# A change to a kernel

A Trainium2 kernel in raw Bass. Each change is traced through the code before it is run; then its result is given, and at the end why.

## The inputs

From the reference program:

~~~python
D_MODEL = 1024
BATCH = 1
SEQ = 256
DEPTH = 1
NSA_WIDTH = D_MODEL // 2
POOL_WIDTH = D_MODEL // 4
SGU_WIDTH = D_MODEL // 4
MIX_WIDTH = NSA_WIDTH + POOL_WIDTH + SGU_WIDTH
NSA_HEADS = 8
NSA_KV_GROUPS = 2
HEADS_PER_GROUP = NSA_HEADS // NSA_KV_GROUPS
HEAD_DIM = NSA_WIDTH // NSA_HEADS
KV_WIDTH = NSA_KV_GROUPS * HEAD_DIM
GATE_WIDTH = NSA_HEADS * 3
CMP_STRIDE = 16
CMP_LEN = 2 * CMP_STRIDE
CMP_HIDDEN = 2 * HEAD_DIM
SEL_BLOCK = 64
SEL_TOPK = 16
N_LOCAL_SEL = 2
SEL_RATIO = SEL_BLOCK // CMP_STRIDE
SEL_AGG = (1.0, 2.0, 2.0, 2.0, 1.0)
FORCE_SCORE = 1e9
WINDOW = 512
Q_BLOCK = 128
REL_BUCKETS = 32
REL_MAX_DIST = 1024
POOL_WINDOWS = (2, 4, 8, 16)
POOL_GROUPS = len(POOL_WINDOWS)
POOL_CH = POOL_WIDTH // POOL_GROUPS
SGU_GROUPS = 4
SGU_CH = SGU_WIDTH // SGU_GROUPS
SGU_CHUNK = 128
IN_WIDTHS = (NSA_WIDTH, KV_WIDTH, KV_WIDTH, KV_WIDTH, KV_WIDTH, KV_WIDTH, KV_WIDTH,
             GATE_WIDTH, POOL_WIDTH, SGU_WIDTH, SGU_WIDTH)
MEM_LEN = 256
def setup_inputs(seed=0):
    out = dict(first_inputs(seed))
    for name, value in second_inputs(seed + 1).items():
        if name != "x":
            out[name + "_2"] = value
    return out
def setup_inputs(seed=0):
    import zlib
    import numpy as np
    out = dict(_drawn_inputs(seed))
    spreads = {}
    factors = {'cmp_b1': 8.0,
     'cmp_b2': 8.0,
     'sgu_norm_b': 8.0,
     'conv_b': 6.794,
     'norm_mix_2': 5.807,
     'gdn_norm_2': 8.0,
     'dsa_q_norm_2': 8.0,
     'dsa_k_norm_2': 8.0,
     'conv_dw_b_2': 8.0,
     'conv_ln_g_2': 64.0,
     'conv_ln_b_2': 43.938,
     'norm_mem_2': 8.0,
     'norm_cross_2': 8.0,
     'xa_q_norm_2': 8.0,
     'xa_k_norm_2': 8.0,
     'norm_mlp_2': 15.185}
    for name, (base, spread) in spreads.items():
        noise = np.random.default_rng([zlib.crc32(name.encode()), seed]).standard_normal(out[name].shape)
        drawn = base * np.exp(spread * noise) if base else spread * noise
        out[name] = __import__('jax').numpy.asarray(drawn.astype(out[name].dtype))
    for name, factor in factors.items():
        out[name] = (out[name] * factor).astype(out[name].dtype)
    return out
~~~

## The kernel

This version passes the check below. Parts that the changes do not touch are left out, as marked.

~~~python
from contextlib import ExitStack
import numpy as np
import concourse.bass as bass
from concourse import mybir
F32 = mybir.dt.float32
F32R = mybir.dt.float32r
ALU = mybir.AluOpType
ACT = mybir.ActivationFunctionType
AX = mybir.AxisListType.X
P = 128
SEQ = 256
TT = SEQ // P
D = 1024
# ... lines 14 to 18 left out
GROUPS = 2
HG = HEADS // GROUPS
HEAD_ORDER = tuple(g * HG + i for i in range(HG) for g in range(GROUPS))
DK = 64
# ... lines 23 to 33 left out
GDN_HEADS = 4
CHUNK = 64
NCHUNK = SEQ // CHUNK
# ... lines 37 to 40 left out
XA_HEADS = 4
# ... lines 42 to 51 left out
def columns(spec):
    at, out = 0, {}
    for name, width in spec:
        out[name] = (at, at + width)
        at += width
    return out, at
# ... lines 58 to 65 left out
CON, NCON = columns([
    ("ident", 128), ("neg_half", 8), ("eps", 8), ("root_scale", 1), ("root_bias", 1), ("pick_col", 16),
# ... lines 68 to 74 left out
def shape_constants():
# ... lines 76 to 81 left out
    same = row // CHUNK == col // CHUNK
    put("ident", np.eye(P))
# ... lines 84 to 100 left out
    put("chunk_keep", np.tile((t % CHUNK != 0).astype(np.float32), (4, 1)))
# ... lines 102 to 114 left out
SPLIT_PRODUCTS = ("mk", "mv", "out", "mq", "wo", "up", "down", "qkv", "z", "out2", "xq", "xwo", "m1", "m2")
# ... lines 116 to 124 left out
def plan():
    tiles = []
# ... lines 127 to 129 left out
    tiles.extend((n,) for n in ("q0", "q1", "bias_row", "kcvc", "kskw", "vsvw", "gates", "pool", "u", "v", "cmp_h", "cmp_kv"))
# ... lines 131 to 146 left out
    tiles.extend((n,) for n in ("ug0", "ug1", "cq", "ck", "abw", "ab", "dq", "dqi", "dk"))
    tiles.append(("qkv", 0))
# ... lines 149 to 152 left out
    norm("mem2")
    tiles.extend((("xk", 0), ("row_sum", "l")))
    tiles.extend(("dl", t, par) for t in range(TT) for par in range(2))
    tiles.extend((("ln_var",), ("xk", 1)))
    tiles.extend(("row_all", "l", i) for i in range(4))
    tiles.extend((("cols",), ("dr", 0), ("dr", 1), ("br", 0), ("br", 1), ("row_sum", "xk")))
    tiles.extend((n, t) for n in ("kA", "vA", "kk", "qk") for t in range(TT))
    tiles.extend(("dpT", t, par) for t in range(TT) for par in range(2))
    tiles.append(("do",))
    tiles.extend(("row_all", "xk", i) for i in range(2))
    for level in range(LEVELS):
        for kind in ("y", "d", "dT"):
            if kind == "y" or level and (kind, level) != ("d", LEVELS - 1):
                tiles.extend((kind, level, t) for t in range(TT))
    tiles.extend((n, t) for n in ("gu", "gw") for t in range(TT))
# ... lines 168 to 176 stand in the diff
    tiles.extend(("xs", t, hp) for t in range(TT) for hp in range(2))
    tiles.extend(("xpT", t, hp) for t in range(TT) for hp in range(2))
    tiles.extend(("xo", c) for c in range(2))
    norm("mlp")
    tiles.extend(("m1", j) for j in range(MLP_UNITS))
    units = ["q0", "q1", "kcvc", "kskw", "vsvw", "gates", "pool", "u", "v", "cmp_w1k", "cmp_w1v"]
    for product in ("mk", "mv", "out", "mq", "wo"):
        units += [(product, c) for c in (MIX_ORDER if product == "out" else range(4))]
    for j in range(FFN_PAIRS + DOWN_LAG):
        if j < FFN_PAIRS:
            units.append(("up", j))
        if j >= DOWN_LAG and j % 2 == 1:
            units.append(("down", (j - DOWN_LAG) // 2))
    units += ["ug0", "ug1", "cq", "ck", "ab"] + [("qkv", i) for i in range(6)] + [("z", 0), ("z", 1)]
    units += [("xk", 0), ("xk", 1), ("xv", 0), ("xv", 1)] + [("out2", i) for i in MIX_ORDER]
    units += [("xq", 0), ("xq", 1), ("xwo", 0), ("xwo", 1)]
    for j in range(MLP_UNITS + MLP_LAG):
        if j < MLP_UNITS:
            units.append(("m1", j))
        if j >= MLP_LAG:
            units.append(("m2", j - MLP_LAG))
    fills = []
    for product in ("mv", "o", "out", "wo", "down", "xv", "out2", "xwo", "m2"):
        fills += [(product, i) for i in range(2 if product in ("o", "xv") else 4)]
    return tiles, units, fills
def block_kernel(nc, a, out):
    ctx = ExitStack()
    with ctx:
        def sb(name, shape):
            return ctx.enter_context(nc.sbuf_tensor(name, shape, F32))
        def sem(name):
            return ctx.enter_context(nc.semaphore(name))
# ... lines 209 to 219 left out
        with nc.sbuf_tensor("arena", [P, ARENA], F32) as arena:
# ... lines 221 to 227 left out
        bias_rows_dram = nc.dram_tensor("bias_rows_scratch", [HEADS, DIST_COLS], F32, kind="Internal").ap()
# ... lines 229 to 232 left out
        def cut(at, *shape):
            n = int(np.prod(shape))
            assert at + n <= ARENA
            v = arena[:, at:at + n]
            if len(shape) == 1:
                return v
            names = "abcd"[:len(shape)]
            return v.rearrange(f"p ({' '.join(names)}) -> p {' '.join(names)}", **dict(zip(names, shape)))
        def cut_split(at, *shape):
            n = int(np.prod(shape))
            assert at >= SPLIT_AT and at + n <= ARENA
            names = "abcd"[:len(shape)]
            return split[:, at - SPLIT_AT:at - SPLIT_AT + n].rearrange(
# ... lines 246 to 249 left out
        ident = conc("ident")
        gains = parc("gains").rearrange("p (s k) -> p s k", k=KD)
        tiles, units, fills = plan()
# ... lines 253 to 255 left out
        tile_full = sem("tile_full")
# ... lines 257 to 267 left out
        def reader(name):
            return tile_read[TILE[name] % NB]
        def acc(name):
            return accs[FILL[name] % 4]
        def acc_filled(name):
            return acc_full, FILL[name] + 1
# ... lines 274 to 302 left out
        last_down = SPLIT[("down", FFN_PAIRS // 2 - 1)]
# ... lines 304 to 353 left out
        row_roots = {tag: sem(f"row_roots_{tag}") for tag in ("l", "xk", "o")}
        scaled_o = sem("gdn_o_scaled")
        level_masked = sem("level_masked")
        first_invT = sem("first_invT_ready")
        xq_squares = sem("xq_squares_ready")
        mem2_in = sem("mem2_in")
        tap3 = sem("gdn_last_tap")
        silu_done = sem("gdn_silu_done")
        idx_sum = sem("index_scores_summed")
        idx_causal = sem("index_scores_causal")
        picked = sem("topk_picked")
        dmask_ready = sem("dsa_mask_ready")
        d_max = sem("dsa_neg_max")
        d_exp = sem("dsa_exp_done")
        d_weighed = sem("dsa_probs_weighed")
        softplus_ln = sem("softplus_ln_ready")
# ... lines 370 to 375 stand in the diff
        kb_ready = sem("kb_ready")
        qe_ready = sem("qe_ready")
        v_news = sem("v_new_ready")
        conv_out = sem("conv31_done")
        conv_out_low = sem("conv31_first_half_done")
        conv_sq_ready = sem("ln_squares_ready")
        conv_norm = sem("ln_normed")
        conv_mix = sem("conv_mix_ready")
        x_max = sem("cross_neg_max")
        x_weighed = sem("cross_probs_weighed")
        relu_sq = sem("mlp_squared")
        relu_high = sem("mlp_square_high")
        mix_tail = sem("mix_tail_ready")
        qT = cut(0, 4, SEQ)
        toeplitz = cut(1024, HEADS, SEQ)
# ... lines 391 to 433 left out
        phases = ((SPLIT_INPUTS, (None, 20480, 8704)), (("mk", "mv"), (None, 20480)),
                  (("out", "mq", "wo", "up", "down"), (None, 20480, 12288, 8192)),
                  (SPLIT_INPUTS_2 + ("qkv", "z"), (None, 20480)),
                  (("out2", "xq", "xwo", "m1", "m2"), (None, 12352, 20480, 8192)))
        for kinds, slots in phases:
            phase_units = [u for u in split_units if (u if isinstance(u, str) else u[0]) in kinds]
            for i, u in enumerate(phase_units):
                at = slots[i % len(slots)]
                slot_of_unit[u] = extra_slot.rearrange("p (s n) -> p s n", s=2) if at is None else cut_split(at, 2, 2048)
                overlapping = [v for v, where in in_slot.items() if where == at or None not in (where, at)
                               and abs(where - at) < 4096]
                held_before[u] = max(overlapping, key=split_units.index) if overlapping else None
                in_slot[u] = at
# ... lines 447 to 458 left out
        ab_cols = small[:, 0:TT * 8].rearrange("p (t n) -> p t n", t=TT)
        top8 = cut(3976, TT, 8)
        dsoft = cut(19704, TT, 2, DSA_HEADS)
        idx_score = [cut(4096 + 256 * t, P * (t + 1)) for t in range(TT)]
        dmask = [cut(4608 + 256 * t, P * (t + 1)) for t in range(TT)]
        relu_l = [[cut(5120 + 1024 * t + 512 * par, 2, P * (t + 1)) for par in range(2)] for t in range(TT)]
        dprobs = [cut(at, DSA_HEADS, P * (t + 1)) for t, at in enumerate((19720, 25600))]
        dprobsT = [cut(4096, 2, TT, SEQ), cut(20480, 2, TT, SEQ)]
        gate_s = cut(10240, 2, SEQ)
        y_pad = cut(10752, 2, CONV_TAPS - 1 + SEQ)
        conv_y = cut(11328, 2, SEQ)
        conv_sq = cut(11840, 2, SEQ)
        conv_term = [cut(9216 + SEQ * i, SEQ) for i in range(2)]
        qkv = cut(12352, 12, SEQ)
        zT = cut(16448, GDN_HEADS, SEQ)
# ... lines 474 to 480 stand in the diff
        qeT = cut(21504, GDN_HEADS, SEQ)
        exp_decay = cut(22528, GDN_HEADS, SEQ)
        xkT = cut(24576, XA_HEADS, SEQ)
        xv = post_gain[:, :].rearrange("p (s n) -> p s n", s=TT)
        AT, qkT, inv, invT, Y, bke, kdec, bv, u_n, wT = [
            [cut(1024 * i + 512 * t, GDN_HEADS, P) for t in range(TT)] for i in range(10)]
        l2_sq = cut(20480, 8, SEQ)
        AT_level = [[cut(at + 512 * t, GDN_HEADS, P) for t in range(TT)] for at in (9216, 8192)]
        oT = cut(2048, GDN_HEADS, SEQ)
        o_sq = cut(0, GDN_HEADS, SEQ)
        xqT = cut(0, XA_HEADS, SEQ)
        xq_sq = cut(1024, XA_HEADS, SEQ)
        xprobs = [cut(2048 + 1024 * t, XA_HEADS, SEQ) for t in range(TT)]
        xprobsT = cut(16448, XA_HEADS, TT, SEQ)
        xsoft = cut(18496, TT, 2, XA_HEADS)
# ... lines 496 to 502 left out
        root_rows = cut(17984, 2, SEQ)
        ROWS = {"l": (qkv[:, 0:8, :], l2_sq, 8, conc("root_scale")[0:8, :], conc("root_bias")[0:8, :], root_rows[0:8, 0, :]),
                "xk": (xkT, mixT[:, 0:4, :], 4, 1.0 / P, eps_col(EPS)[0:4, :], root_rows[0:4, 1, :]),
                "o": (oT, o_sq, 4, 1.0 / P, eps_col(EPS)[0:4, :], root_rows[0:4, 0, :])}
# ... lines 507 to 510 left out
        hT_free = {"mix": None, "memkv": full(("v",)), "mem": acc_filled(("mv", 3)), "ffn": full(("mq", 3))}
        hT_free.update({"mix2": full(("up", FFN_PAIRS - 1)), "mem2": full(("z", 1)), "cross": acc_filled(("xv", 1)),
# ... lines 513 to 524 left out
        for u in units:
# ... lines 526 to 528 left out
            if last_unit[product] == u:
                LAST_OF_UNIT[u] = acc_filled((product, 1 if product == "xv" else 3))
# ... lines 531 to 542 left out
        def source(u):
            at = {"q0": 0, "q1": 256, "kcvc": 512, "kskw": 768, "vsvw": 1024, "gates": 1280, "pool": 1304,
                  "u": 1560, "v": 1816}
            if u in at:
                n = 24 if u == "gates" else 256
                return (KD, n), cols(w_in, at[u], n)
# ... lines 549 to 554 left out
            kind, i = u
            wide = {"mk": "w_mk", "mq": "w_mq"}
            tall = {"mv": "w_mv", "out": "w_out", "wo": "w_mo", "down": "w_down"}
            if kind in wide:
                return (KD, 256), cols(a[wide[kind]].rearrange("(k p) c -> p k c", p=P), 256 * i, 256)
            if kind in tall:
                return (2, D), rows(a[tall[kind]], i)
            if kind == "up":
                return (KD, 256), cols(w_up, 256 * i, 256)
            if kind == "qkv":
                return (KD, 256), cols(w_in2, 256 * i, 256)
            if kind == "z":
                return (KD, 256), cols(w_in2, 1536 + 256 * i, 256)
            if kind == "xk":
                return (KD, 256), cols(xa_wkv, 256 * i, 256)
            if kind == "xv":
                return (4, 512), xa_wkv[:, 4 * i:4 * i + 4, 512:1024]
            if kind == "xq":
                return (KD, 256), cols(a["xa_wq"].rearrange("(k p) c -> p k c", p=P), 256 * i, 256)
            if kind == "m1":
                return (KD, 256), cols(a["mlp_w1"].rearrange("(k p) c -> p k c", p=P), 256 * i, 256)
            return (2, D), rows(a[{"out2": "w_out2", "xwo": "xa_wo", "m2": "mlp_w2"}[kind]], i)
# ... lines 577 to 604 left out
        def _(pool):
# ... lines 606 to 644 left out
            pool.wait_ge(consts_in, 16)
            link(pool.tensor_tensor(pool_s, pool_s, conc("inv_count").rearrange("p (c t) -> p c t", c=2), ALU.mult))
            pool.tensor_tensor(pool_d, pool_s, pool_a[:, :, 16:272], ALU.subtract).then_inc(pooled, 1)
            for t in range(TT):
                pool.wait_ge(sgu_stat, t + 1)
                link(pool.tensor_scalar(stat(("sgu", t), 1), stat(("sgu", t), 1), EPS, None, ALU.add))
                pool.tensor_tensor(stat(("sgu", t), 1), stat(("sgu", t), 1), conc("neg_half")[:, 0:1],
                                   ALU.pow).then_inc(sgu_rstd, 1)
            load_post_gain(0)
            for name in STATS:
                if name[0] in ("mem2", "cross", "mlp"):
                    continue
                if name[0] not in ("mix", "sgu"):
                    rstd(name, name[0].endswith("_post"))
                if name in (("mem", 1), ("ffn", 1)):
# ... lines 660 to 665 stand in the diff
            def conv_taps(first, end):
                for w in range(first, end):
                    term = conv_term[w % 2]
                    link(pool.tensor_scalar(term, y_pad[:, 1, w:w + SEQ], dw[:, 1, w:w + 1], None, ALU.mult))
                    ins = pool.tensor_tensor(conv_y[:, 1, :], conv_y[:, 1, :], term, ALU.add)
                    if w == CONV_TAPS - 1:
                        ins.then_inc(conv_out, 1)
                    else:
                        link(ins)
            def causal_index(t):
                pool.wait_ge(idx_sum, t + 1)
                pool.affine_select(out=idx_score[t], in_=idx_score[t], compare_op=ALU.is_ge, fill=FUTURE, base=P * t,
                                   pattern=[[-1, P * (t + 1)]], channel_multiplier=1).then_inc(idx_causal, 1)
            conv_taps(1, 18)
            causal_index(0)
# ... lines 681 to 689 left out
            for t in range(TT):
                pool.wait_ge(gamma_exp, t + 1)
                for h in range(GDN_HEADS):
                    pool.tensor_tensor(inv[t][:, h, :], Y[t][:, h, :], conc("tri_strict"), ALU.mult)
                for h in range(GDN_HEADS):
# ... lines 695 to 697 left out
            for level in range(LEVELS):
# ... lines 699 to 702 left out
                for t in range(TT):
                    pool.wait_ge(*(full(("y", level - 2, t)) if level >= 2 else drained(("kk", t))))
                    pool.tensor_tensor(AT_level[level % 2][t], AT[t], masks[:, level, :].unsqueeze(1).broadcast_to(
                        [P, GDN_HEADS, P]), ALU.mult).then_inc(level_masked, 1)
# ... lines 707 to 710 left out
        def _(act):
# ... lines 712 to 776 left out
            for kv in range(2):
                ins = act.activation(cmp_hT[:, kv, 0:30], bank(("cmp_h",))[:, 32 * kv:32 * kv + 30],
                                     ACT.Gelu_apprx_tanh, bias=b1[:, kv:kv + 1])
# ... lines 780 to 805 left out
            for t in range(TT):
                for half in range(2):
                    f = ("mv", 2 * t + half)
                    act.wait_ge(*acc_filled(f))
# ... lines 810 to 815 left out
            for i in range(2):
                act.wait_ge(*acc_filled(("o", i)))
# ... lines 818 to 823 left out
            def post_squares(product, stage):
                for t in range(TT):
                    act.wait_ge(*acc_filled((product, 2 * t + 1)))
# ... lines 827 to 880 left out
            post_squares("down", "down_post")
# ... lines 882 to 892 left out
                act.activation(sq, src, ACT.Sqrt, scale=scale, bias=eps_col(bias)).then_inc(reader(name), 1)
            act.wait_ge(*full(("normT", "mix2", 1, 1)))
            act.dma_start(xn[:, :, :], a["mem2"].rearrange("(t p) d -> p t d", p=P)).then_inc(mem2_in, 16)
            high_parts(upto("cq"))
            drain(("ug1",), gate_s, halves(("ug1",)), ACT.Sigmoid).then_inc(reader(("ug1",)), 1)
            act.wait_ge(mem2_in, 16)
            for t in range(TT):
                square(("mem2", t), [xn[:, t, :]])
            high_parts(upto("ck"))
            drain(("cq",), cqT, halves(("cq",))).then_inc(reader(("cq",)), 1)
            high_parts(upto(("qkv", 0)))
            drain(("ck",), ckvT, bank(("ck",))[:, 0:SEQ])
            act.activation(kidxT, bank(("ck",))[:, SEQ:512], ACT.Copy).then_inc(reader(("ck",)), 1)
            high_parts(upto(("qkv", 1)))
            name = ("abw",)
# ... lines 908 to 913 stand in the diff
            link(act.activation(row_tmp[0:4, 1, :], row_tmp[0:4, 0, :], ACT.Abs))
            link(act.activation(row_tmp[0:4, 1, :], row_tmp[0:4, 1, :], ACT.Exp, scale=-1.0))
            act.activation(a_rate[0:4, :], parc("a_log")[0:4, :], ACT.Exp)
            act.activation(row_tmp[0:4, 1, :], row_tmp[0:4, 1, :], ACT.Ln, bias=1.0).then_inc(softplus_ln, 1)
            drain(("dq",), dqT, halves(("dq",))).then_inc(reader(("dq",)), 1)
            drain(("dqi",), dqiT, halves(("dqi",))).then_inc(reader(("dqi",)), 1)
            drain(("dk",), dkT, bank(("dk",))[:, 0:SEQ])
            act.activation(dv, bank(("dk",))[:, SEQ:SEQ + P].rearrange("p (t d) -> p t d", t=TT), ACT.Copy
                           ).then_inc(reader(("dk",)), 1)
            act.wait_ge(*drained(("dk",)))
            across_squares("dq")
            across_squares("dk")
            gconv = parc("gdn_conv").rearrange("p (c w) -> p c w", w=4)
            def gdn_last_tap(i):
                name = ("qkv", i)
# ... lines 929 to 947 left out
            link(act.activation(row_tmp[0:4, 0, :], gate_rows[0:4, 3, :], ACT.Exp))
            act.activation(gate_rows[0:4, 2, :], gate_rows[0:4, 2, :], ACT.Exp).then_inc(decay_exp, 1)
# ... lines 950 to 961 left out
            def row_square(tag):
                raw, sq, n = ROWS[tag][:3]
# ... lines 964 to 966 left out
            def row_root(tag):
                _, _, n, scale, bias, roots = ROWS[tag]
                name = ("row_sum", tag)
                drain(name, roots, bank(name)[0:n, 0:SEQ], ACT.Sqrt, scale=scale, bias=bias).then_inc(reader(name), 1)
            act.wait_ge(silu_done, 6)
            row_square("l")
            drain(("xk", 0), xkT[:, 0:2, :], halves(("xk", 0))).then_inc(reader(("xk", 0)), 1)
# ... lines 974 to 989 left out
            drain(("xk", 1), xkT[:, 2:4, :], halves(("xk", 1))).then_inc(reader(("xk", 1)), 1)
            act.wait_ge(*drained(("xk", 1)))
            row_square("xk")
# ... lines 993 to 999 left out
            row_root("xk")
# ... lines 1001 to 1006 left out
            for level in range(1, LEVELS):
                for t in range(TT):
                    name = ("y", level, t)
                    drain(name, Y[t], bank(name)[:, :].rearrange("p (h d) -> p h d", h=GDN_HEADS)).then_inc(reader(name), 1)
            for t in range(TT):
                drain(("gu", t), u_n[t], bank(("gu", t))[:, :].rearrange("p (h d) -> p h d", h=GDN_HEADS)
                      ).then_inc(reader(("gu", t)), 1)
            for t in range(TT):
                drain(("gw", t), wT[t], bank(("gw", t))[:, :].rearrange("p (h d) -> p h d", h=GDN_HEADS)
                      ).then_inc(reader(("gw", t)), 1)
            high_parts(upto(("out2", MIX_ORDER[0])))
            for n in range(NCHUNK):
                name = ("go", n)
                drain(name, oT[:, :, CHUNK * n:CHUNK * n + CHUNK],
                      bank(name)[:, 0:4 * CHUNK].rearrange("p (h i) -> p h i", h=GDN_HEADS)).then_inc(reader(name), 1)
            act.wait_ge(*drained(("go", NCHUNK - 1)))
# ... lines 1023 to 1025 left out
            for t in range(TT):
                act.wait_ge(*acc_filled(("xv", t)))
# ... lines 1028 to 1077 left out
        def _(dve):
# ... lines 1079 to 1087 left out
            def drain_norm(stage):
# ... lines 1089 to 1092 left out
                def low_rows(t, half):
                    high, low = act_s[stage]
                    at = slice(4 * half, 4 * half + 4), slice(P * t, P * t + P)
                    dve.wait_ge(*high_there(("rows", stage, t, half)))
                    dve.tensor_tensor(low[:, *at], hT[:, *at], high[:, *at], ALU.subtract).then_inc(acts_low, 1)
                for t, half in pieces:
                    name = ("normT", stage, t, half)
                    dve.wait_ge(*full(name))
                    g = gains[:, GAIN[stage], 4 * half:4 * half + 4].unsqueeze(2).broadcast_to([P, 4, P])
# ... lines 1102 to 1126 left out
            for kv in range(2):
                for g in range(GROUPS):
                    v = pairs[:, kv, g, :].rearrange("p (c j e) -> p j c e", j=8, e=2)
                    for hi in range(2):
                        ins = dve.tensor_tensor(blocks[:, kv, 8 * hi:8 * hi + 8, g, :], v[:, :, hi:hi + NCMP, 0],
                                                pos[:, kv, 8 * hi:8 * hi + 8].unsqueeze(2).broadcast_to([P, 8, NCMP]), ALU.add)
# ... lines 1133 to 1191 left out
            dve.tensor_tensor(mixT[:, 4:6, :], bank(name)[:, :].rearrange("p (c t) -> p c t", c=2),
                              parc("pool_scale").unsqueeze(2).broadcast_to([P, 2, SEQ]), ALU.mult).then_inc(reader(name), 1)
            name = ("sgu_out",)
            dve.wait_ge(*full(name))
            for c in range(2):
                ins = dve.tensor_tensor(mixT[:, 6 + c, :].rearrange("p (t i) -> p t i", t=TT),
                                        bank(name)[:, SEQ * c:SEQ * c + SEQ].rearrange("p (t i) -> p t i", t=TT),
                                        parc("sgu_bias")[:, P * c:P * c + P].unsqueeze(1).broadcast_to([P, TT, P]), ALU.add)
# ... lines 1200 to 1205 left out
            for t in range(TT):
# ... lines 1207 to 1211 left out
                dve.tensor_tensor(cmp_p[:, t, :, 0:NCMP], cmp_p[:, t, :, 0:NCMP],
                                  den[:, :, 0:1].broadcast_to([P, HEADS, NCMP]), ALU.mult).then_inc(weighed, 1)
                for h in range(HEADS):
                    dve.tensor_tensor(probs[t][h], probs[t][h],
                                      den[:, h, 1:3].unsqueeze(2).broadcast_to([P, 2, P * (t + 1)]), ALU.mult
# ... lines 1217 to 1225 left out
            for h in range(HEADS):
# ... lines 1227 to 1230 left out
                elif h == 6:
                    dve.wait_ge(*acc_filled(("o", 0)))
# ... lines 1233 to 1270 left out
            for t in range(TT):
                for hp in range(2):
# ... lines 1273 to 1275 left out
                    dve.tensor_tensor(mprobs[t][:, 2 * hp:2 * hp + 2, :], mprobs[t][:, 2 * hp:2 * hp + 2, :],
                                      den.unsqueeze(2).broadcast_to([P, 2, SEQ]), ALU.mult).then_inc(weighed, 1)
# ... lines 1278 to 1303 left out
            def gate_times_value(j):
                dve.wait_ge(gate_act, j + 1)
                if j >= 4:
                    dve.wait_ge(unit_spent, SPENT[("down", (j - 4) // 2)])
# ... lines 1308 to 1318 left out
            post_norm("down", "down_post", 3)
# ... lines 1320 to 1376 left out
            dec, last_less = gate_rows[0:4, 3, :], gate_rows[0:4, 2, :]
# ... lines 1378 to 1381 left out
            def by_chunk(v):
                return v.rearrange("p (n i) -> p n i", n=NCHUNK)
            dve.tensor_tensor(by_chunk(last_less), by_chunk(dec)[:, :, CHUNK - 1:CHUNK].broadcast_to([4, NCHUNK, CHUNK]),
# ... lines 1385 to 1428 left out
            dve.tensor_tensor(gate_rows[0:4, 1, :], gate_rows[0:4, 0, :], u_row, ALU.mult).then_inc(rows_ready, 1)
            drain_norm("mem2")
            def row_inverse(tag):
                roots = ROWS[tag][5]
                dve.wait_ge(*drained(("row_sum", tag)))
                dve.reciprocal(roots, roots).then_inc(row_roots[tag], 1)
# ... lines 1435 to 1448 left out
            for t in range(TT):
# ... lines 1450 to 1452 left out
                dve.tensor_tensor(dprobs[t], dprobs[t], den.unsqueeze(2).broadcast_to([P, DSA_HEADS, P * (t + 1)]),
# ... lines 1454 to 1461 left out
            dve.tensor_tensor(conv_y, conv_y, conv_sq[:, 0:1, :].broadcast_to([P, 2, SEQ]), ALU.mult).then_inc(conv_norm, 1)
# ... lines 1463 to 1484 left out
            dve.tensor_tensor(qeT, qT2, exp_decay, ALU.mult).then_inc(qe_ready, 1)
            row_inverse("xk")
            def heads(name):
                return bank(name)[:, :].rearrange("p (h d) -> p h d", h=GDN_HEADS)
            def col(t, kind):
                return gate_cols[:, t, kind, :].unsqueeze(2).broadcast_to([P, GDN_HEADS, P])
            for t in range(TT):
                name = ("kA", t)
                dve.wait_ge(*full(name))
                dve.tensor_tensor(bke[t], heads(name), col(t, 1), ALU.mult)
                dve.tensor_tensor(kdec[t], heads(name), col(t, 2), ALU.mult).then_inc(reader(name), 1)
            for t in range(TT):
                name = ("vA", t)
                dve.wait_ge(*full(name))
                dve.tensor_tensor(bv[t], heads(name), col(t, 0), ALU.mult).then_inc(reader(name), 1)
            for kind, dst, decay in (("kk", AT, inv), ("qk", qkT, Y)):
                for t in range(TT):
                    name = (kind, t)
                    dve.wait_ge(*full(name))
                    dve.wait_ge(gamma_ready, t + 1)
                    dve.tensor_tensor(dst[t], heads(name), decay[t], ALU.mult).then_inc(reader(name), 1)
# ... lines 1506 to 1515 left out
            for i in range(2):
                name = ("row_all", "xk", i)
# ... lines 1518 to 1521 left out
            eye = ident.unsqueeze(1).broadcast_to([P, GDN_HEADS, P])
            for t in range(TT):
# ... lines 1524 to 1528 left out
                dve.scalar_tensor_tensor(out=inv[t], in0=heads(name), scalar=-1.0, in1=eye, op0=ALU.mult,
                                         op1=ALU.add).then_inc(reader(name), 1)
            for level in range(1, LEVELS):
                for kind, dst in (("d", inv), ("dT", invT)):
                    if (kind, level) == ("d", LEVELS - 1):
                        continue
                    for t in range(TT):
                        name = (kind, level, t)
                        dve.wait_ge(*full(name))
                        dve.scalar_tensor_tensor(out=dst[t], in0=heads(name), scalar=-1.0, in1=dst[t],
                                                 op0=ALU.mult, op1=ALU.add).then_inc(reader(name), 1)
            for n in range(NCHUNK):
                t, r = n // 2, slice(CHUNK * (n % 2), CHUNK * (n % 2) + CHUNK)
                if n == 0:
                    dve.wait_ge(*drained(("gu", 0)))
                    dve.tensor_copy(v_new[r, :, :], u_n[t][r, :, :]).then_inc(v_news, 1)
                else:
                    name = ("ws", n)
                    dve.wait_ge(*full(name))
                    dve.wait_ge(*drained(("gu", t)))
                    dve.scalar_tensor_tensor(out=v_new[r, :, :], in0=heads(name)[r, :, :], scalar=-1.0, in1=u_n[t][r, :, :],
                                             op0=ALU.mult, op1=ALU.add).then_inc(reader(name), 1)
                if n < NCHUNK - 1:
# ... lines 1552 to 1562 stand in the diff
            low_parts(upto(("out2", MIX_ORDER[0])))
            dve.wait_ge(row_squares, 3)
            dve.wait_ge(*drained(("go", NCHUNK - 1)))
            dve.scalar_tensor_tensor(out=zT, in0=oT, scalar=parc("gdn_norm"), in1=zT, op0=ALU.mult, op1=ALU.mult
                                     ).then_inc(scaled_o, 1)
            row_inverse("o")
            low_parts(upto(("out2", MIX_ORDER[1])))
            for c in MIX_ORDER[:2]:
                low_mix("out2", c, mixT[:, 2 * c:2 * c + 2, :]).then_inc(acts_low, 1)
            dve.wait_ge(scaled_o, 1)
            for i in range(2):
                name = ("row_all", "o", i)
                dve.wait_ge(*full(name))
                dve.tensor_tensor(mixT[:, 2 * i:2 * i + 2, :], zT[:, 2 * i:2 * i + 2, :],
                                  bank(name)[:, :].rearrange("p (c t) -> p c t", c=2), ALU.mult).then_inc(reader(name), 1)
# ... lines 1578 to 1580 left out
            def add_product(product):
                for t in range(TT):
                    for half in range(2):
                        f = (product, 2 * t + half)
                        c = slice(512 * half, 512 * half + 512)
                        dve.wait_ge(*acc_filled(f))
# ... lines 1587 to 1601 left out
            for t in range(TT):
                for hp in range(2):
# ... lines 1604 to 1606 left out
                    dve.tensor_tensor(xprobs[t][:, 2 * hp:2 * hp + 2, :], xprobs[t][:, 2 * hp:2 * hp + 2, :],
                                      den.unsqueeze(2).broadcast_to([P, 2, SEQ]), ALU.mult).then_inc(x_weighed, 1)
# ... lines 1609 to 1632 left out
        def _(pe):
            def open_tile(name):
                i = TILE[name]
                if i >= NB:
                    pe.wait_ge(tile_read[i % NB], i // NB)
                return banks[i % NB]
            def keep_clock_up(ps, steps):
                for _ in range(steps):
                    pe.matmul(ps[:, :], ident, con[:, 0:512], start=True, stop=True)
            def norm_T(stage, first):
                if stage in WARM_BEFORE:
                    keep_clock_up(open_tile(("normT", stage, 0, 0)), WARM_BEFORE[stage])
                for t in range(TT):
                    pe.wait_ge(normed, first + t + 1)
                    for half in range(2):
                        ps = open_tile(("normT", stage, t, half))
                        for k in range(4):
                            c = P * (4 * half + k)
                            ins = pe.transpose(ps[:, P * k:P * k + P], xn[:, t, c:c + P], ident)
# ... lines 1652 to 1763 left out
            for kv, u in enumerate(("cmp_w1k", "cmp_w1v")):
                pe.wait_ge(*loaded(u))
                w = weights(u, CMP_PAIRS, P)
                for j in range(CMP_PAIRS):
                    ins = pe.matmul(ps[:, 32 * kv:32 * kv + 30], w[:, j, :],
                                    blocks[:, kv, j, :, :].rearrange("p g c -> p (g c)"),
# ... lines 1770 to 1810 left out
            for h in range(4):
                for t in range(TT):
                    at = SEQ * (h // 2) + P * t
                    ins = pe.matmul(ps[64 * (h % 2):64 * (h % 2) + 64, at:at + P], v_n[:, t, 64 * h:64 * h + 64],
# ... lines 1815 to 1826 left out
            for t in range(TT):
                pe.wait_ge(weighed, 1 + t * (HEADS + 1))
                ps = open_tile(("cmp_pT", t))
                for g in range(GROUPS):
                    ins = pe.transpose(ps[:, P * g:P * g + P],
                                       cmp_p[:, t, HG * g:HG * g + HG, :].rearrange("p h c -> p (h c)"), ident)
                ins.then_inc(tile_full, 1)
            def probs_T(h):
                for t in range(TT):
                    pe.wait_ge(weighed, 1 + t * (HEADS + 1) + h + 1)
                    ps = open_tile(("pT", t, h))
                    for j in range(2):
                        for s in range(t + 1):
                            at = P * (j * (t + 1) + s)
                            ins = pe.transpose(ps[:, at:at + P], probs[t][h][:, j, P * s:P * s + P], ident)
# ... lines 1842 to 1892 left out
            for t in range(TT):
                for hp in range(2):
                    pe.wait_ge(weighed, TT * (HEADS + 1) + 2 * t + hp + 1)
                    ps = open_tile(("mpT", t, hp))
                    for j in range(2):
                        for s in range(TT):
                            at = P * (2 * j + s)
                            ins = pe.transpose(ps[:, at:at + P], mprobs[t][:, 2 * hp + j, P * s:P * s + P], ident)
# ... lines 1901 to 1915 left out
            open_product("down")
            for j in range(FFN_PAIRS + DOWN_LAG):
# ... lines 1918 to 1922 left out
                if j >= DOWN_LAG and j % 2 == 1:
                    i = (j - DOWN_LAG) // 2
                    pe.wait_ge(gated, 2 * i + 2)
                    if i == FFN_PAIRS // 2 - 1:
                        split_last_units([("down", i)], False,
                                         lambda n, p, kk, t: prod_s[(2 * i + kk) % 4][:, p, P * t:P * t + P])
                    else:
                        split_product_unit(("down", i), i == 0, False,
# ... lines 1931 to 1955 left out
            for n in range(2):
                for t in range(TT):
                    at = SEQ * n + P * t
                    ins = pe.transpose(ps[0:4, at:at + P], ab_cols[:, t, 4 * n:4 * n + 4], ident)
# ... lines 1960 to 1984 left out
                    ps = open_tile(("il", t, par))
                    pe.wait_ge(*drained(("dqi",)))
                    n = P * (t + 1)
                    r = slice(DK * par, DK * par + DK)
                    for j in range(2):
                        ins = pe.matmul(ps[:, n * j:n * j + n], dqiT[r, j, P * t:P * t + P], kidxT[r, 0:n],
                                        start=True, stop=True)
                    ins.then_inc(tile_full, 1)
            for i in range(1, 6):
                split_pair(("qkv", i), "mix2")
            split_pair(("z", 0), "mix2")
            pe.wait_ge(conv_out_low, 1)
            pe.wait_ge(conv_out, 1)
            ps = open_tile(("ln_mean",))
            for c in range(2):
# ... lines 2000 to 2007 stand in the diff
                ps = open_tile(("row_sum", tag))
                for h in range(n):
                    lo = 8 - h
# ... lines 2011 to 2021 stand in the diff
            pair_of_chunks(("xk", 0), ("xk", 0))
            row_sum("l")
            pe.wait_ge(across_done, ACROSS["dk"] + 1)
            for t in range(TT):
                for par in range(2):
                    ps = open_tile(("dl", t, par))
                    n = P * (t + 1)
                    r = slice(DK * par, DK * par + DK)
                    for j in range(2):
                        ins = pe.matmul(ps[:, n * j:n * j + n], dqT[r, j, P * t:P * t + P], dkT[r, 0:n],
                                        start=True, stop=True)
                    ins.then_inc(tile_full, 1)
            pe.wait_ge(conv_sq_ready, 1)
            ps = open_tile(("ln_var",))
            for c in range(2):
                ins = pe.matmul(ps[:, 0:SEQ], conc("ones"), conv_sq[:, c, :], start=(c == 0), stop=(c == 1))
            ins.then_inc(tile_full, 1)
            pair_of_chunks(("xk", 1), ("xk", 1))
            for i in range(4):
                row_all("l", i)
            pe.wait_ge(rows_ready, 1)
            ps = open_tile(("cols",))
            for t in range(TT):
                for kind in range(4):
                    at = 16 * t + 4 * kind
                    ins = pe.transpose(ps[:, at:at + 4], gate_rows[0:4, kind, P * t:P * t + P], ident[0:4, 0:4])
            ins.then_inc(tile_full, 1)
            for tag, kind in (("dr", 3), ("br", 0)):
# ... lines 2050 to 2056 stand in the diff
            qT2, kT2, vT2 = qkv[:, 0:4, :], qkv[:, 4:8, :], qkv[:, 8:12, :]
            for i in range(4):
                pe.wait_ge(*drained(("row_all", "l", i)))
            for tag, src in (("kA", kT2), ("vA", vT2)):
                for t in range(TT):
                    ps = open_tile((tag, t))
                    for h in range(GDN_HEADS):
                        ins = pe.transpose(ps[:, P * h:P * h + P], src[:, h, P * t:P * t + P], ident)
                    ins.then_inc(tile_full, 1)
            pe.wait_ge(*drained(("br", 1)))
            for tag, moving in (("kk", kbT), ("qk", qT2)):
                for t in range(TT):
                    ps = open_tile((tag, t))
                    for h in range(GDN_HEADS):
                        ins = pe.matmul(ps[:, P * h:P * h + P], kT2[:, h, P * t:P * t + P], moving[:, h, P * t:P * t + P],
                                        start=True, stop=True)
                    ins.then_inc(tile_full, 1)
            def four(name, lhs, rhs):
                ps = open_tile(name)
                for h in range(GDN_HEADS):
                    ins = pe.matmul(ps[:, P * h:P * h + P], lhs(h), rhs(h), start=True, stop=True)
                ins.then_inc(tile_full, 1)
            for t in range(TT):
                pe.wait_ge(d_weighed, t + 1)
                for par in range(2):
                    ps = open_tile(("dpT", t, par))
                    for j in range(2):
                        for s in range(t + 1):
                            at = P * (j * (t + 1) + s)
                            ins = pe.transpose(ps[:, at:at + P], dprobs[t][:, 2 * j + par, P * s:P * s + P], ident)
# ... lines 2087 to 2097 left out
            for i in range(2):
                row_all("xk", i)
# ... lines 2100 to 2113 left out
            for level in range(LEVELS):
                for t in range(TT):
# ... lines 2116 to 2118 left out
                    four(("y", level, t), lambda h: AT_level[level % 2][t][:, h, :],
                         lambda h: inv[t][:, h, :] if level else ident)
# ... lines 2121 to 2133 left out
            cross_values(1)
            for t in range(TT):
                pe.wait_ge(*drained(("dT", LEVELS - 1, t)))
                four(("gu", t), lambda h: invT[t][:, h, :], lambda h: bv[t][:, h, :])
            for t in range(TT):
                four(("gw", t), lambda h: bke[t][:, h, :], lambda h: invT[t][:, h, :])
            pe.wait_ge(qe_ready, 1)
            for t in range(TT):
                pe.wait_ge(*drained(("gw", t)))
                pe.wait_ge(*drained(("qk", t)))
            for n in range(NCHUNK):
                t, lo = n // 2, CHUNK * (n % 2)
                r = slice(lo, lo + CHUNK)
                if n:
                    cross_values(1)
# ... lines 2149 to 2172 stand in the diff
            for i in range(2):
                row_all("o", i)
            split_product("out2", MIX_ORDER)
            norm_T("cross", 12)
            drained_norm("cross")
            pair_of_chunks(("xq", 0), ("xq", 0))
            rows_split("cross")
            split_pair(("xq", 1), "cross")
            ps = open_tile(("xq_sums",))
            pe.wait_ge(xq_squares, 2)
            for t in range(TT):
                for h in range(XA_HEADS):
                    at = XA_HEADS * t + h
                    ins = pe.matmul(ps[:, at:at + 1], xq_sq[:, h, P * t:P * t + P], conc("ones")[:, 0:1], start=True, stop=True)
            ins.then_inc(tile_full, 1)
            for i in range(2):
                pe.wait_ge(*drained(("xq", i)))
            for i in range(2):
                pe.wait_ge(*drained(("row_all", "xk", i)))
# ... lines 2192 to 2199 left out
            for t in range(TT):
                for hp in range(2):
                    pe.wait_ge(x_weighed, 2 * t + hp + 1)
                    ps = open_tile(("xpT", t, hp))
                    for j in range(2):
                        for s in range(TT):
                            at = P * (2 * j + s)
                            ins = pe.transpose(ps[:, at:at + P], xprobs[t][:, 2 * hp + j, P * s:P * s + P], ident)
# ... lines 2208 to 2250 left out
def small_parameters(i):
# ... lines 2252 to 2261 left out
    both["cmp_b2v"] = np.broadcast_to(np.tile(a("cmp_b2")[0, 1], GROUPS), (P, P))
# ... lines 2263 to 2266 left out
    both["sgu_g"] = np.broadcast_to(a("sgu_norm_g")[0], (P, 256))
    both["sgu_b"] = np.broadcast_to(a("sgu_norm_b")[0], (P, 256))
# ... lines 2269 to 2288 left out
def kernel(**inputs):
# ... lines 2290 to 2294 left out
    kv = w_in[:, 768:1280].reshape(D, 2, 2, GROUPS * DK).transpose(0, 2, 1, 3).reshape(D, 512)
# ... lines 2296 to 2298 left out
    arrays = {
        "x": i["x"][0], "mem": i["mem"][0], "params": small_parameters(i), "consts": shape_constants(),
        "hots": bucket_one_hots(), "w_in": np.concatenate([q, w_in[:, 512:768], kv, w_in[:, 1280:]], 1), "cmp_w1": i["cmp_w1"][0].reshape(2, CMP_LEN * DK, P),
# ... lines 2302 to 2309 left out
    for n, v in arrays.items():
        v = np.ascontiguousarray(v)
        feed[f"in_{n}"] = v
        args[n] = nc.dram_tensor(f"in_{n}", v.shape, mybir.dt.from_np(v.dtype), kind="ExternalInput").ap()
    out = nc.dram_tensor("out_x", (SEQ, D), F32, kind="ExternalOutput").ap()
# ... lines 2315 to 2317 left out
~~~

## The check

Each version is built for the chip and then run in the instruction-level simulator with its race detector on. The run must end, and the outputs must be finite and agree with the reference within bounds. A version can fail by a data race, a semaphore race, a deadlock, NaN or inf, wrong values, a read of memory that it has not written, or a refusal by the build. The simulator fills memory that was never written with NaN and refuses most reads of bytes that still belong to an earlier tile. The race detector takes semaphore waits and drains, with what follows from them, as order. Queue order serves between TensorE's matmuls and transposes, except in the row-tile case below; on another engine it does not order a compute instruction's write after an earlier compute instruction's read, whatever the distance. It also counts as data races, when nothing orders them, two engines on one PSUM bank and 32-partition quadrant, reads included; two matmuls from different row tiles of one tiling mode into one bank and quadrant; and two Pool instructions in which different Q7 cores both read or both write the same 16 partitions, the cores being counted from each operand's start partition. A wait on an engine's compute instruction covers its earlier compute instructions. Most reads of SBUF or PSUM bytes last written under another tensor's name are refused, padding included.

## Change 1, to the kernel above

~~~diff
--- before.py
+++ after.py
@@ -168,9 +168,9 @@
     for n in range(NCHUNK):
         if n:
             tiles.append(("ws", n))
-        tiles.append(("go", n))
         if n < NCHUNK - 1:
             tiles.append(("kv", n))
+        tiles.append(("go", n))
     tiles.extend((("row_sum", "o"), ("row_all", "o", 0), ("row_all", "o", 1)))
     norm("cross")
     tiles.extend((("xq", 0), ("xq", 1), ("xq_sums",)))
@@ -370,6 +370,7 @@
         decay_sum = sem("decay_summed")
         decay_exp = sem("decay_exps_ready")
         rows_ready = sem("gate_rows_ready")
+        rows_cleared = sem("row_tiles_cleared")
         gamma_diff = sem("gamma_exponents")
         gamma_exp = sem("gamma_exp_done")
         gamma_ready = sem("gammas_masked")
@@ -474,7 +475,7 @@
         gate_rows = cut(15424, 4, SEQ)
         row_tmp = cut(17472, 2, SEQ)
         gate_cols = cut(18496, TT, 4, GDN_HEADS)
-        state = cut(18528, GDN_HEADS, P)
+        state = [cut(at, GDN_HEADS, P) for at in (18528, 512)]
         v_new = cut(19040, GDN_HEADS, P)
         a_rate = cut(19552, 1)
         kbT = cut(20480, GDN_HEADS, SEQ)
@@ -660,6 +661,9 @@
                     load_post_gain(1 if name[0] == "mem" else 2)
             for t in range(TT):
                 rstd(("mem2", t), False)
+            pool.wait_ge(*acc_filled(("down", 3)))
+            pool.memset(gate_rows, 0.0)
+            pool.memset(root_rows, 0.0).then_inc(rows_cleared, 1)
             dw = parc("conv_dw").rearrange("p (c w) -> p c w", c=2)
             pool.wait_ge(*drained(("ug0",)))
             link(pool.tensor_scalar(conv_y[:, 1, :], y_pad[:, 1, 0:SEQ], dw[:, 1, 0:1], parc("dw_b")[:, 1:2], ALU.mult, ALU.add))
@@ -908,6 +912,7 @@
             abw = bank(name)[:, 0:24].rearrange("p (t n) -> p t n", t=TT)
             drain(name, ab_cols, abw[:, :, 0:8])
             act.activation(w_idx, abw[:, :, 8:12], ACT.Copy, scale=1.0 / 16).then_inc(reader(name), 1)
+            act.wait_ge(rows_cleared, 1)
             drain(("ab",), row_tmp[0:4, 0, :], bank(("ab",))[0:4, 0:SEQ], ACT.Identity, bias=parc("dt_bias")[0:4, :])
             act.activation(gate_rows[0:4, 0, :], bank(("ab",))[0:4, SEQ:512], ACT.Sigmoid).then_inc(reader(("ab",)), 1)
             act.wait_ge(*drained(("ab",)))
@@ -1552,11 +1557,11 @@
                     name = ("kv", n)
                     dve.wait_ge(*full(name))
                     if n == 0:
-                        dve.tensor_copy(state, heads(name)).then_inc(reader(name), 1)
+                        dve.tensor_copy(state[0], heads(name)).then_inc(reader(name), 1)
                     else:
                         for h in range(GDN_HEADS):
                             at = CHUNK * n + CHUNK - 1
-                            ins = dve.scalar_tensor_tensor(out=state[:, h, :], in0=state[:, h, :],
+                            ins = dve.scalar_tensor_tensor(out=state[n % 2][:, h, :], in0=state[(n - 1) % 2][:, h, :],
                                                            scalar=exp_decay[:, h, at:at + 1], in1=heads(name)[:, h, :],
                                                            op0=ALU.mult, op1=ALU.add)
                         ins.then_inc(reader(name), 1)
@@ -2000,8 +2005,8 @@
                 ins = pe.matmul(ps[:, 0:SEQ], conc("ones"), conv_y[:, c, :], start=(c == 0), stop=(c == 1))
             ins.then_inc(tile_full, 1)
             split_pair(("z", 1), "mix2")
-            def pick_row(n, h):
-                return ident[0:n, h:h + 1].broadcast_to([n, P])
+            def pick_row(h):
+                return ident[:, h:h + 1].broadcast_to([P, P])
             def row_sum(tag):
                 sq, n = ROWS[tag][1:3]
                 pe.wait_ge(row_squares, ("l", "xk", "o").index(tag) + 1)
@@ -2011,11 +2016,10 @@
                     ins = pe.matmul(ps[0:n, 0:SEQ], conc("pick_col")[:, lo:lo + n], sq[:, h, :], start=(h == 0), stop=(h == n - 1))
                 ins.then_inc(tile_full, 1)
             def row_all(tag, i):
-                n, roots = ROWS[tag][2], ROWS[tag][5]
                 pe.wait_ge(row_roots[tag], 1)
                 ps = open_tile(("row_all", tag, i))
                 for j in range(2):
-                    ins = pe.matmul(ps[:, SEQ * j:SEQ * j + SEQ], pick_row(n, 2 * i + j), roots, start=True, stop=True)
+                    ins = pe.matmul(ps[:, SEQ * j:SEQ * j + SEQ], pick_row(2 * i + j), root_rows[:, int(tag == "xk"), :], start=True, stop=True)
                 ins.then_inc(tile_full, 1)
             norm_T("mem2", 10)
             drained_norm("mem2")
@@ -2050,7 +2054,7 @@
                 for i in range(2):
                     ps = open_tile((tag, i))
                     for j in range(2):
-                        ins = pe.matmul(ps[:, SEQ * j:SEQ * j + SEQ], pick_row(4, 2 * i + j), gate_rows[0:4, kind, :],
+                        ins = pe.matmul(ps[:, SEQ * j:SEQ * j + SEQ], pick_row(2 * i + j), gate_rows[:, kind, :],
                                         start=True, stop=True)
                     ins.then_inc(tile_full, 1)
             row_sum("xk")
@@ -2149,24 +2153,24 @@
                     pe.wait_ge(*drained(("kv", n - 1)))
                     ps = open_tile(("ws", n))
                     for h in range(GDN_HEADS):
-                        ins = pe.matmul(ps[r, P * h:P * h + P], wT[t][:, h, r], state[:, h, :], start=True, stop=True)
+                        ins = pe.matmul(ps[r, P * h:P * h + P], wT[t][:, h, r], state[(n - 1) % 2][:, h, :], start=True, stop=True)
                     ins.then_inc(tile_full, 1)
                     cross_values(1)
                     pe.wait_ge(*drained(("ws", n)))
                 else:
                     pe.wait_ge(v_news, 1)
-                ps = open_tile(("go", n))
-                for h in range(GDN_HEADS):
-                    o = ps[:, CHUNK * h:CHUNK * h + CHUNK]
-                    if n:
-                        pe.matmul(o, state[:, h, :], qeT[:, h, CHUNK * n:CHUNK * n + CHUNK], start=True, stop=False)
-                    ins = pe.matmul(o, v_new[r, h, :], qkT[t][r, h, r], start=(n == 0), stop=True)
-                ins.then_inc(tile_full, 1)
                 if n < NCHUNK - 1:
                     ps = open_tile(("kv", n))
                     for h in range(GDN_HEADS):
                         ins = pe.matmul(ps[:, P * h:P * h + P], kdec[t][r, h, :], v_new[r, h, :], start=True, stop=True)
                     ins.then_inc(tile_full, 1)
+                ps = open_tile(("go", n))
+                for h in range(GDN_HEADS):
+                    o = ps[:, CHUNK * h:CHUNK * h + CHUNK]
+                    if n:
+                        pe.matmul(o, state[(n - 1) % 2][:, h, :], qeT[:, h, CHUNK * n:CHUNK * n + CHUNK], start=True, stop=False)
+                    ins = pe.matmul(o, v_new[r, h, :], qkT[t][r, h, r], start=(n == 0), stop=True)
+                ins.then_inc(tile_full, 1)
             cross_values(1)
             row_sum("o")
             cross_values(2)
~~~

### Trace

1. Hunks in order.
 - `plan()`: `kv` precedes `go`, shifting bank numbers for chunks 0 to 2.
 - New semaphore `rows_cleared`.
 - `state` becomes two buffers, columns 18528 and 512, each 512 wide.
 - Pool: wait on `acc_filled(("down", 3))`, memsets of `gate_rows` and `root_rows`, one increment.
 - ACT: wait on `rows_cleared` before draining `ab`.
 - DVE: state update reads one buffer and writes the other.
 - PE: `pick_row` takes 128 partitions; `row_all`, `dr` and `br` contract over 128.
 - PE chunk loop: `kv` is issued before `go`, with state indices.

2. Does the tile list match the PE issue order? New list: kv0, go0, ws1, kv1, go1, ws2, kv2, go2, ws3, go3. The loop opens kv0, go0; then ws1, kv1, go1; ws2, kv2, go2; ws3, go3. At n=3 the guard `n < NCHUNK - 1` skips `kv` in both. There are ten tiles as before, so later indices are unchanged and `tile_full` counts agree.

3. Can bank reuse produce a cycle? `open_tile` waits for the previous tenant's reader. DVE reads ws and kv tiles in the order ws1, kv1, ws2, kv2, ws3. ACT reads go0 to go3, each needing only its own full count. No DVE instruction inside the chunk loop waits on a `go` drain; the wait on go3 comes after the loop. Each tile's reader can therefore proceed once PE fills it. Before kv0, PE has already waited for both `gw` drains. No circular wait appears, whatever small value NB has. Two tenants of a bank stay separated by the reader semaphore, which also orders cross-engine PSUM use and different row tiles.

4. State values by chunk. n=0: DVE copies kv0 into `state[0]`. n=1: PE waits for `drained(("kv", 0))`, and ws1 reads index (1-1)%2=0. DVE reads `state[0]` and writes `state[1]`. go1, now after kv1, reads index 0, the state before chunk 1, as the former order did. n=2: ws2 and go2 read `state[1]`; DVE reads 1 and writes 0. n=3: ws3 and go3 read `state[0]`, the value from chunk 2. The recurrence is unchanged.

5. Can DVE overwrite a state that PE still reads? The n=2 write to `state[0]` follows `full(("kv", 2))`. PE issued go1 before kv2, and that wait covers PE's earlier instructions, so ws1 and go1 have finished reading. The n=1 write to `state[1]` follows full(kv1), and nothing reads `state[1]` as state before that. go2's read of `state[1]` meets no later state write. On DVE alone, the n=1 read of `state[0]` before the n=2 write is ordered too: kv1's reader increment, PE's wait before ws2, then full(kv2). The DVE read after its own write at n=1 closes the same way through kv0 and ws1.

6. Who else owns columns 512 to 1023? `AT[1]` is `cut(512, GDN_HEADS, P)`. Pool reads `AT[t]` to build `AT_level` and increments `level_masked`. The PE wait before each `y` product is in left-out lines, but that product needs the masked operand. `y`, `dT` and then `gu` precede kv1, so `AT[1]` is dead by the first write. `o_sq` covers 0 to 1023 and belongs to the normalisation after chunk 3. ACT waits for its go3 drain; go3 follows PE's wait for `drained(("kv", 2))`, so DVE's read and PE's go2 read of `state[1]` are both finished. `oT` starts at 2048 and `qkT` at 1024. `state[1]` is written in full by the four heads at n=1 before PE reads it.

7. Does `v_new` lose protection from the later go? n=0 uses partitions 0-63, n=1 uses 64-127, n=2 uses 0-63 again. DVE's n=2 write waits for full(ws2), after go0 on PE; its n=3 write waits for full(ws3), after go1. kv0's input is covered by `v_news`, and kv1 and kv2 by the ws drains. `kdec` was written earlier by the same DVE, so those waits cover it.

8. The widened products: do rows outside the old ones hold numbers? `gate_rows` is 15424 to 16447 and `root_rows` 17984 to 18495, both memset on all 128 partitions through the arena. The identity column picks row h and multiplies the rest by zero. For "o", rows 4-7 of slot 0 still carry finite reciprocals from "l", which vanish. "l" and "xk" rows above 8 and 4 are zeros. `gate_rows` kinds 3 and 0 hold four live rows plus zeros. Both matmul operands have 128 partitions, fp32, and output 256 columns per product, two per bank; legal.

9. Do the memsets destroy live data? The "down" phase has a split slot at 12288 to 16383, overlapping `gate_rows`. The new wait `acc_filled(("down", 3))` comes after the final down product, so PE has finished those weights. Pool has additionally passed `rstd(("mem2", 1), False)`, whose squares ACT produces after the mix2 transposes and the ug1 drain. The fourth phase uses only the extra slot and 20480. `qkv` ends at 15424, `row_tmp` ends at 17984, `zT` covers 16448 to 17471, and `gate_cols` starts at 18496: no overlap. Buffers defined in left-out lines cannot be checked.

10. Are the clears ordered before the live rows? ACT waits for `rows_cleared` 1 before writing `row_tmp`, `gate_rows` row 0 and later the roots. The increment sits on the second memset and covers the first. DVE's gate computation needs ACT's softplus and increments `rows_ready`; PE waits for that before `dr` and `br`. `row_all` waits for `row_roots`, set by DVE after ACT's root drain. The clear therefore precedes every 128-row read. There is one increment and one waiter, so no ambiguity arises.

11. Can that wait deadlock? Pool needs the mem2 squares; ACT issues them before the cq and ck drains and so before this wait. The down fill is older still. Pool's next work, the convolution, is behind the memset and is not required by it.

12. Later tenants of the widened reads: `out2` has a split slot at 12352 to 16447, but PE's `dr` and `br` reads precede its reads of `qkv` for kA, vA and kk, which that slot must outwait as well. `xprobsT` covers 16448 to 18495 and is filled after `row_all("o", i)` on PE. Both memset operands start at partition 0, so each Q7 core stays on its own partitions.

13. The riskiest new access is DVE's write into the alternate state buffer while `go` still runs. The wait on `full(("kv", n))`, with `go` of the previous chunk ahead of it on PE, closes it. The memset over old down weights is next, closed by `acc_filled(("down", 3))`. Residual doubt lies in left-out buffers sharing 512 to 1023 or the cleared rows. The forecast is a pass.

Verdict before the run: it passes the check (chance of passing: 86 in 100).

### Result

The version passed the check. It also gave the right result on a Trainium2 chip.

## Why change 1 passed

A near version failed with a data race:

~~~text
RaceCondition: Single-core race (core 0)
WRITE(arena) without proper synchronization with prior op READ(arena) which is PE instruction #3495, but this WRITE is only synchronized with PE instructions through #3494.
Prior Instruction I-7177 :  PE Matmult wait:S[tile_read1]>=53 out=[dt.float32@work1_set:[[512, 128], [1, 64]]] in=[dt.float32@arena_set+21568:[[26624, 128], [1, 64]], dt.float32@arena_set+18528:[[26624, 128], [1, 128]]] start_tensor_calc=True stop_tensor_calc=False tile_size=(128, 128) tile_position=(0, 0) 
[cut]
~~~

From that version to this one:

~~~diff
--- before.py
+++ after.py
@@ -476,5 +476,5 @@
         row_tmp = cut(17472, 2, SEQ)
         gate_cols = cut(18496, TT, 4, GDN_HEADS)
-        state = cut(18528, GDN_HEADS, P)
+        state = [cut(at, GDN_HEADS, P) for at in (18528, 512)]
         v_new = cut(19040, GDN_HEADS, P)
         a_rate = cut(19552, 1)
@@ -1558,9 +1558,9 @@
                     dve.wait_ge(*full(name))
                     if n == 0:
-                        dve.tensor_copy(state, heads(name)).then_inc(reader(name), 1)
+                        dve.tensor_copy(state[0], heads(name)).then_inc(reader(name), 1)
                     else:
                         for h in range(GDN_HEADS):
                             at = CHUNK * n + CHUNK - 1
-                            ins = dve.scalar_tensor_tensor(out=state[:, h, :], in0=state[:, h, :],
+                            ins = dve.scalar_tensor_tensor(out=state[n % 2][:, h, :], in0=state[(n - 1) % 2][:, h, :],
                                                            scalar=exp_decay[:, h, at:at + 1], in1=heads(name)[:, h, :],
                                                            op0=ALU.mult, op1=ALU.add)
@@ -2154,5 +2154,5 @@
                     ps = open_tile(("ws", n))
                     for h in range(GDN_HEADS):
-                        ins = pe.matmul(ps[r, P * h:P * h + P], wT[t][:, h, r], state[:, h, :], start=True, stop=True)
+                        ins = pe.matmul(ps[r, P * h:P * h + P], wT[t][:, h, r], state[(n - 1) % 2][:, h, :], start=True, stop=True)
                     ins.then_inc(tile_full, 1)
                     cross_values(1)
@@ -2169,5 +2169,5 @@
                     o = ps[:, CHUNK * h:CHUNK * h + CHUNK]
                     if n:
-                        pe.matmul(o, state[:, h, :], qeT[:, h, CHUNK * n:CHUNK * n + CHUNK], start=True, stop=False)
+                        pe.matmul(o, state[(n - 1) % 2][:, h, :], qeT[:, h, CHUNK * n:CHUNK * n + CHUNK], start=True, stop=False)
                     ins = pe.matmul(o, v_new[r, h, :], qkT[t][r, h, r], start=(n == 0), stop=True)
                 ins.then_inc(tile_full, 1)
~~~

The easiest place to break is the state update at `n == 1`. `kv` is now issued before `go`, so DVE's `dve.wait_ge(*full(name))` on kv1 covers PE only through kv1. go1 may still be reading the old state.

`state = [cut(at, GDN_HEADS, P) for at in (18528, 512)]`, with DVE writing `state[n % 2]` while go reads `state[(n - 1) % 2]`, puts that write elsewhere. go1 reads columns from 18528 and the update writes from 512. `state[0]` is written again at n=2 after full(kv2). PE issues go1 ahead of kv2, so that wait covers go1. go2's reads of `state[1]` meet no later state write.

The near version had one buffer. Its message shows PE #3495 reading `arena_set+18528` and `arena_set+21568`. Since 21568 = 21504 + 64, this is `qeT` for head 0 of chunk 1, the first matmul of go1. Synchronization reaches only #3494, likely the last kv1 matmul. The unordered write is likely DVE's in-place update for n=1. In the kernel before change 1, go1 was issued before kv1, so the same wait covered it. The deciding rule, from the check and the code, is that a wait on an engine's compute instruction covers its earlier compute instructions, not later ones.

The trace in hindsight. The forecast was right. Steps 4 and 5 decide it, and step 13 names the same access and its closing line. Step 3 is false in "DVE reads ws and kv tiles in the order ws1, kv1, ws2, kv2, ws3": DVE reads kv0 first, six tiles in all. The conclusion stands, because kv0 waits for nothing that ACT's go drains hold up. Steps 6, 9 and 12 rested partly on left-out lines: the wait before each `y` product, unseen buffers, and the load waits for `out2`. The passed check and the correct chip result leave no fault showing from reuse of column 512 or from the cleared rows.

To carry over. When a consumer product is moved behind the product whose completion releases an in-place update, check whether that wait still covers the consumer's reads. If not, check that the update waits for the consumer too or writes another buffer, and with another buffer find the wait that orders the next write to the first one.
